# A change to a kernel

A Trainium2 kernel in raw Bass. Each change is traced through the code before it is run; then its result is given, and at the end why.

## The inputs

From the reference program:

~~~python
D_MODEL = 1024
BATCH = 1
SEQ = 2048
DEPTH = 1
D_MIX = D_MODEL
D_REC = D_MIX // 2
D_ATT = D_MIX - D_REC
N_LRU_BLOCKS = 8
LRU_BLOCK = D_REC // N_LRU_BLOCKS
LRU_C = 8.0
CONV_WIDTH = 4
HEAD_DIM = 64
N_HEADS = D_ATT // HEAD_DIM
DILATED_PATTERNS = ((128, 1), (512, 4), (2048, 16))
ROPE_THETA = 10000.0
NORM_EPS = 1e-6
NEG_INF = -1e30
D_IN_PROJ = 2 * D_REC + 4 * D_ATT
SPLIT_IDX = (D_REC, 2 * D_REC, 2 * D_REC + D_ATT, 2 * D_REC + 2 * D_ATT, 2 * D_REC + 3 * D_ATT)
DEPTH_2 = 2
GRID_W = 64
CTX_LEN = 256
BRANCH = 256
MIX_WIDTH = 4 * BRANCH
CONV_K = 3
ATT_HEADS = 4
ATT_KV_HEADS = 2
Q_BLOCK = 128
HG_HEADS = 4
HG_DK = BRANCH // HG_HEADS
HG_DV = BRANCH // HG_HEADS
HG_CHUNK = 64
FN_GROUPS = 4
FN_DIM = BRANCH // FN_GROUPS
EPS = 1e-6
IN_SPLITS = (256, 256, 256, 256,
             256, 128, 128, 256,
             256, 256, 256, 256, 256,
             256, 256)
IN_COLS = 3584
_drawn_inputs = setup_inputs
def setup_inputs(seed=0):
    out = dict(first_inputs(seed))
    for name, value in second_inputs(seed + 1).items():
        if name != "x":
            out[name + "_2"] = value
    return out
def setup_inputs(seed=0):
    import zlib
    import numpy as np
    out = dict(_drawn_inputs(seed))
    spreads = {}
    factors = {'conv_b': 3.954,
     'b_rg_a': 30.417,
     'b_rg_x': 8.0,
     'ctx_2': 8.0,
     'c_ctx_2': 8.0,
     'b_mod_2': 2.754,
     'q_norm_g_2': 8.0,
     'k_norm_g_2': 8.0,
     'hgrn_lb_2': 6.21,
     'hgrn_norm_g_2': 4.027}
    for name, (base, spread) in spreads.items():
        noise = np.random.default_rng([zlib.crc32(name.encode()), seed]).standard_normal(out[name].shape)
        drawn = base * np.exp(spread * noise) if base else spread * noise
        out[name] = __import__('jax').numpy.asarray(drawn.astype(out[name].dtype))
    for name, factor in factors.items():
        out[name] = (out[name] * factor).astype(out[name].dtype)
    return out
~~~

## The kernel

This version passes the check below. Parts that the changes do not touch are left out, as marked.

~~~python
from contextlib import ExitStack, contextmanager
import numpy as np
import concourse.bass as bass
from concourse import mybir
F32 = mybir.dt.float32
F32R = mybir.dt.float32r
I32 = mybir.dt.int32
ALU = mybir.AluOpType
ACT = mybir.ActivationFunctionType
AXX = mybir.AxisListType.X
P = 128
D = 1024
S = 2048
KT = D // P
NT = S // P
CH = 512
GC = 256
# ... lines 18 to 20 left out
CT = DREC // P
H1 = 8
HD = 64
# ... lines 24 to 29 left out
    def at(self, n):
        return self.base + n
class Env:
    def __init__(self, nc, A):
        self.nc, self.A = nc, A
# ... lines 35 to 39 left out
        self.free = []
        self.made = 0
    def sem(self, name):
        if name not in self.sems:
            if self.free:
                self.sems[name] = self.free.pop()
            else:
                self.made += 1
                self.sems[name] = Sem(self.stack.enter_context(self.nc.semaphore(f"{name}_{self.made}")))
        return self.sems[name]
    def retire(self, *names):
        self.free += [self.sems.pop(n) for n in names]
    @contextmanager
    def stage(self):
        before = set(self.sems)
        yield
        self.retire(*sorted(n for n in self.sems if n not in before and n not in LASTING))
    def sb(self, ctx, name, shape, dt=F32):
        self.n_names += 1
        return ctx.enter_context(self.nc.sbuf_tensor(f"{name}_{self.n_names}", shape, dt))
# ... lines 60 to 65 left out
    def load_groups(self, eng, upto):
        for g in range(self.loaded, min(upto, len(self.groups))):
# ... lines 68 to 70 left out
            eng.dma_start(self.wring[:, g % 2, :, :],
                          ap[:, c0:c0 + GC].rearrange("(k p) c -> p k c", p=P)).then_inc(self.sem(f"w_loaded{g % 2}").h, 16)
# ... lines 73 to 78 left out
        self.eng, self.sem, self.n = eng, sem, 0
# ... lines 80 to 85 left out
def stage_vectors(env, slots):
    nc, A = env.nc, env.A
# ... lines 88 to 95 left out
    place, tile, at = {}, 0, 0
# ... lines 97 to 102 left out
    env.place = place
# ... lines 104 to 106 left out
    with ExitStack() as ctx:
# ... lines 108 to 132 left out
        def _(pe):
# ... lines 134 to 138 left out
            pe.transpose(ps2[:, 0:NT], posf[:, :], env.ident[0:NT, 0:NT]).then_inc(tr.h, 1)
# ... lines 140 to 190 left out
        def _(act):
            load_mod_groups(env, act, 1, slots)
            act.wait_ge(ev.h, 1)
            act.activation(env.csilu[:, :], env.vcols[:, place["c"][0], 0:24], ACT.Silu).then_inc(env.sem("csilu").h, 1)
# ... lines 195 to 208 left out
MC = 512
# ... lines 210 to 215 left out
def stage_mod(env, slots, gate):
    nc, A = env.nc, env.A
    used, rc, bd, tn = env.sem("mod_w_used"), env.sem("mod_row"), env.sem("gate_row"), env.sem("mod_turned")
    with ExitStack() as ctx:
        row = env.sb(ctx, "mod_rows", [1, 4, MC])
# ... lines 221 to 224 left out
        pt = env.banks(ctx, "ps_cols", 1)[0]
        block = ctx.enter_context(nc.Block())
        @block.sync
        def _(sp):
            sp.dma_start(brow[:, :], A["b_ada"][:, 2 * D:].to_broadcast([P, D])).then_inc(bd.h, 16)
            sp.dma_start(mul[:, :], A["norm_post"].to_broadcast([P, D])).then_inc(bd.h, 16)
            env.load_groups(sp, env.next_group + 2)
        @block.tensor
        def _(pe):
# ... lines 234 to 238 left out
            pe.wait_ge(env.sem("csilu").h, 1)
# ... lines 240 to 248 left out
        def _(act):
            for g in range(4):
                act.wait_ge(used.h, g + 1)
                act.activation(row[:, g, :], ps[g][0:1, :], ACT.Copy).then_inc(rc.h, 1)
# ... lines 253 to 271 left out
def stage_norm(env, hT, pieces):
# ... lines 273 to 281 left out
    sq, ms, rs, xn, tb = env.sem("x_squared"), env.sem("x_mean"), env.sem("x_rstd"), env.sem("x_normed"), env.sem("x_turned")
# ... lines 283 to 285 left out
    with ExitStack() as ctx:
# ... lines 287 to 316 left out
        def _(pool):
            for i in range(len(tiles)):
                pool.wait_ge(ms.h, ms.at(i + 1))
                pool.tensor_tensor(st[:, 2, i:i + 1], st[:, 1, i:i + 1], env.mhalf[:, :], ALU.pow).then_inc(rs.h, 1)
        @block.vector
        def _(dve):
# ... lines 323 to 329 left out
            def mean(i):
                dve.wait_ge(sq.h, sq.at(i + 1))
                dve.tensor_scalar(st[:, 1, i:i + 1], st[:, 0, i:i + 1], 1.0 / D, EPS, ALU.mult, ALU.add).then_inc(ms.h, 1)
# ... lines 333 to 359 left out
    for s_, c_ in ((sq, n), (ms, n), (rs, n), (xn, n), (tb, 8 * g), (ev[0], 4 * g), (ev[1], 4 * g)):
        s_.base += c_
def stage_recurrent(env, hT, yaT, sumsq):
    nc, A = env.nc, env.A
    g0 = env.next_group
    NCH = S // CH
    xe, ge, cv, gm, sg = env.sem("xa_out"), env.sem("ga_out"), env.sem("conv_done"), env.sem("gate_mm"), env.sem("gate_act")
    pm_x, pm_g = env.sem("xa_mm"), env.sem("ga_mm")
    ab, sd, rt, ix, yd, y2, ss = (env.sem(n) for n in ("decay_done", "decay_sq", "root_done", "gated_in", "ya_done",
                                                       "ya_squared", "ya_summed"))
    with ExitStack() as ctx:
# ... lines 371 to 431 left out
        def _(act):
            chain = Link(act, env.sem("act_chain"))
            for c in range(CT):
# ... lines 435 to 458 left out
                act.activation(rr[:, :], yaT[:, c, :], ACT.Square).then_inc(y2.h, 1)
# ... lines 460 to 468 left out
        def _(dve):
            link = Link(dve, env.sem("dve_chain"))
            link(dve.memset(xp[:, 0:3], 0.0))
            cw, cb = env.cols("conv_w", 16), env.cols("conv_b", 4)
            for c in range(CT):
# ... lines 474 to 491 left out
                dve.tensor_tensor(yaT[:, c, :], mm_[:, :], gs[:, c % 2, :], ALU.mult).then_inc(yd.h, 1)
# ... lines 493 to 495 left out
    for s_, c_ in ((xe, CT * NCH), (ge, CT * NCH), (pm_x, CT * NCH), (pm_g, CT * NCH), (cv, CT), (gm, 2 * CT * NCH),
                   (sg, 2 * CT * NCH), (ab, 2 * CT), (sd, CT), (rt, CT), (ix, CT), (yd, CT), (y2, CT), (ss, CT)):
        s_.base += c_
    env.next_group += 4
def stage_qkvg(env, hT, QT, KTt, v_d, gb_d):
# ... lines 501 to 508 left out
    with ExitStack() as ctx:
# ... lines 510 to 514 left out
        pt = env.banks(ctx, "ps_qk", 2)
# ... lines 516 to 555 left out
        def _(act):
            def copy_turned(b):
                for pr in range(2):
# ... lines 559 to 562 left out
                    act.activation(dst, pt[n % 2][:, :], ACT.Copy, scale=-(HD ** -0.5) if g < 2 else 1.0).then_inc(tc.h, 1)
# ... lines 564 to 568 left out
            for u in range(4 * NT):
# ... lines 570 to 572 left out
                act.activation(vb[:, u % NRO, :], ps[u % 4][:, 0:GC], ACT.Copy if u < 2 * NT else ACT.Silu).then_inc(av.h, 1)
# ... lines 574 to 579 left out
        def _(dve):
            for r in range(4 * NT):
                t = r % NT
                src = ps[r % 4][:, 0:GC].rearrange("p (h a e) -> p h a e", a=2, e=HD // 2)
# ... lines 584 to 589 left out
                for h in range(2):
                    dve.tensor_tensor(a[:, :, h, :], src[:, :, h, :], env.cosF[:, t, h, None, :].to_broadcast(shp), ALU.mult)
                for h in range(2):
                    ins = dve.tensor_tensor(b[:, :, h, :], src[:, :, 1 - h, :],
                                            env.sinF[:, t, h, None, :].to_broadcast(shp), ALU.mult)
# ... lines 595 to 600 left out
                    pool.wait_ge(tq.h, tq.at(2 * ((r - NRN) // 4) + 2))
                pool.tensor_tensor(nat[:, r % NRN, :], ta[:, r % 2, :], tb[:, r % 2, :], ALU.add).then_inc(st.h, 1)
    for s_, c_ in ((mmd, UN), (av, 4 * NT), (rd, 4 * NT), (st, 4 * NT), (tq, 2 * NT), (tc, 2 * NT)):
        s_.base += c_
# ... lines 605 to 611 stand in the diff
        nblk = S // dil // P
        for t in range(NT):
            n, r = (t, 0) if dil == 1 else ((t // dil, t % dil) if nblk > 1 else (0, t))
            q = (P * dil * n + r, dil)
            w = 1 if n == 0 else 2
            kc0 = P * dil * (n - w + 1) + r
            vt = [t] if w == 1 else [t - dil if dil > 1 else t - 1, t]
            for hh in range(2):
                plan.append((p, t, hh, q, (kc0, dil), w, vt))
    U = len(plan)
    smm, sm_, ex, tm, tc0, tc1, pvm, pvc = (env.sem(n) for n in (
# ... lines 623 to 634 stand in the diff
        block = ctx.enter_context(nc.Block())
        @block.sync
        def _(sp):
            views = [v_d.rearrange("(t p) c -> p t c", p=P),
                     v_d.rearrange("(n i r) c -> i n (r c)", i=P, r=4),
                     v_d.rearrange("(i r) c -> i (r c)", r=16)]
            def load_v(p):
                if p == 2:
                    sp.wait_ge(pvm.h, pvm.at(2 * NT))
                dst = V[:, p % 2, :, :]
                if p == 1:
                    dst = dst.rearrange("i (n r) c -> i n (r c)", r=4)
# ... lines 647 to 655 stand in the diff
                sp.wait_ge(ex.h, ex.at(4 * (u + 1)))
                rows = res_d[p][q0:q0 + dil * (P - 1) + 1:dil, :]
# ... lines 658 to 665 stand in the diff
                p, t, hh, (q0, dil), (k0, _), w, vt = plan[u]
                if u >= 2:
                    pe.wait_ge(sm_.h, sm_.at(4 * (u - 1)))
                for odd in range(2):
                    for j in range(2):
                        pair, lo = 2 * hh + j, HD * odd
                        mm = pe.matmul(ps[2 * (u % 2) + odd][:, j * 2 * P:j * 2 * P + w * P],
                                       QT[lo:lo + HD, pair, q0:q0 + dil * (P - 1) + 1:dil],
                                       KTt[lo:lo + HD, pair, k0:k0 + dil * (w * P - 1) + 1:dil], start=True, stop=True)
                mm.then_inc(smm.h, 1)
            def turn(u):
                w = plan[u][5]
                pe.wait_ge(ex.h, ex.at(4 * (u + 1)))
                for b in range(2):
                    if u >= 1:
                        c = (tc0, tc1)[b]
                        pe.wait_ge(c.h, c.at(u))
                    for j in range(2):
                        for x in range(w):
                            mm = pe.transpose(pt[b][:, (j * w + x) * P:(j * w + x + 1) * P],
                                              pr[:, u % 2, 2 * b + j, x * P:(x + 1) * P], env.ident[:, :])
                    mm.then_inc(tm.h, 1)
            def values(u):
                p, t, hh, _, _, w, vt = plan[u]
                if u % (2 * NT) == 0:
                    pe.wait_ge(vl[p % 2].h, vl[p % 2].at(16 * (p // 2 + 1)))
                if u >= 2:
                    pe.wait_ge(pvc.h, pvc.at(u - 1))
                for b in range(2):
                    c = (tc0, tc1)[b]
                    pe.wait_ge(c.h, c.at(u + 1))
                    for j in range(2):
# ... lines 698 to 712 stand in the diff
        @block.vector
        def _(dve):
            def minima(u):
                p, t, hh, _, _, w, _ = plan[u]
                dve.wait_ge(smm.h, smm.at(u + 1))
                if u >= 2:
                    dve.wait_ge(tm.h, tm.at(2 * (u - 1)))
# ... lines 720 to 722 left out
                for b in range(2):
                    for j in range(2):
                        h = slot_head(hh, b, j)
                        dve.tensor_tensor_reduce(sc[:, u % 2, 2 * b + j, 0:w * P],
                                                 ps[2 * (u % 2) + b][:, j * 2 * P:j * 2 * P + w * P],
                                                 env.mask1[:, (2 - w) * P:2 * P], 1.0, 3e38, ALU.add, ALU.min,
                                                 res[:, (u // 2) % 2, H1 * HD + h:H1 * HD + h + 1]).then_inc(sm_.h, 1)
            def copies(u):
                p, t, hh, _, _, w, _ = plan[u]
# ... lines 732 to 743 stand in the diff
                    minima(u + 1)
                copies(u)
                if u >= 1:
                    keep(u - 1)
            keep(U - 1)
        @block.scalar
        def _(act):
            for u in range(U + 1):
                if u < U:
                    p, t, hh, _, _, w, _ = plan[u]
                    for b in range(2):
                        for j in range(2):
                            h = slot_head(hh, b, j)
                            act.wait_ge(sm_.h, sm_.at(4 * u + 2 * b + j + 1))
                            act.activation(pr[:, u % 2, 2 * b + j, 0:w * P], sc[:, u % 2, 2 * b + j, 0:w * P], ACT.Exp,
                                           bias=res[:, (u // 2) % 2, H1 * HD + h:H1 * HD + h + 1], scale=-1.0,
                                           accum_out=res[:, (u // 2) % 2, H1 * HD + H1 + h:H1 * HD + H1 + h + 1])\
                               .then_inc(ex.h, 1)
                if u >= 1:
                    v = u - 1
                    w = plan[v][5]
# ... lines 765 to 780 stand in the diff
    xld = [env.sem(f"o_x{i}") for i in range(NB)]
    order = [(kind, t - lag) for t in range(NT + 2) for kind, lag in (("y", 0), ("m", 2)) if 0 <= t - lag < NT]
    nth = {step: n + 1 for n, step in enumerate(order)}
    yb, tm, tc, mmd, st = (env.sem(n) for n in ("yb_done", "yb_turned", "yb_copied", "out_mm", "out_sum"))
# ... lines 785 to 788 left out
    with ExitStack() as ctx:
        wo = env.sb(ctx, "w_out", [P, KT, D])
        r = env.sb(ctx, "res_rows", [P, NB, 3, RW])
        gb = env.sb(ctx, "gb_rows", [P, NB, H1 * HD])
        xr = env.sb(ctx, "x_res", [P, NB, D])
        sm = env.sb(ctx, "smalls", [P, 2, 12, H1])
        ybn = env.sb(ctx, "yb_rows", [P, 2, H1 * HD])
        junk = env.sb(ctx, "junk", [P, 2, D])
        ybT = env.sb(ctx, "yb_t", [P, 2, 4, P])
# ... lines 798 to 804 stand in the diff
        pM = env.banks(ctx, "ps_mod2", 1)[0]
        pA = env.banks(ctx, "ps_oa", 2)
        pB = [env.banks(ctx, f"ps_ob{i}", 2) for i in range(2)]
        pT = env.banks(ctx, "ps_ybt", 1)
        block = ctx.enter_context(nc.Block())
# ... lines 810 to 815 stand in the diff
                        sp.wait_ge(yb.h, yb.at(t - NB + 1))
                    rows = slice(t * P, (t + 1) * P)
                    for p in range(3):
                        sp.dma_start(r[:, t % NB, p, :], res_d[p][rows, :]).then_inc(ld[t % NB].h, 16)
                    sp.dma_start(gb[:, t % NB, :], gb_d[rows, :]).then_inc(ld[t % NB].h, 16)
# ... lines 821 to 825 left out
                if t >= 3:
                    v = t - 3
                    sp.wait_ge(st.h, st.at(v + 1))
                    sp.dma_start(h_d[v * P:(v + 1) * P, :], mix[:, v % 2, :]).then_inc(hs[v % 2].h, 16)
            sp.wait_ge(gcs.h, gcs.at(2))
            for l in range(2):
                for v in range(2):
                    r0 = (2 * l + v) * KT
                    sp.dma_start(gate_d[l][v].rearrange("a (m p) -> (a m) p", p=P), grow[r0:r0 + KT, :]).then_inc(gdn.h, 16)
            for i in range(2):
                sp.wait_ge(hs[i].h, hs[i].at(16 * (NT // 2)))
            sp.wait_ge(gdn.h, gdn.at(64))
        @block.gpsimd
        def _(pool):
            pool.wait_ge(pw_in.h, pw_in.at(1))
            pool.tensor_tensor(rst[:, 1, :], rst[:, 0, :], env.mhalf[:, :].to_broadcast([P, NT]), ALU.pow).then_inc(ra.h, 1)
            for kind, t in order:
                c = 1 if kind == "y" else 4
                pool.wait_ge(pw_in.h, pw_in.at(1 + nth[kind, t]))
# ... lines 845 to 861 stand in the diff
                        pe.wait_ge(tc.h, tc.at(t))
                    for j in range(4):
                        mm = pe.transpose(pT[0][:, j * P:(j + 1) * P], ybn[:, t % 2, j * P:(j + 1) * P], env.ident[:, :])
                    mm.then_inc(tm.h, 1)
# ... lines 866 to 869 left out
                for part, (bank, freed, ago) in enumerate(((pA, pa, 1), (pB[v % 2], pb, 2))):
# ... lines 871 to 874 left out
                    for half in range(2):
                        for k in range(4):
                            lhs = yaT[:, k, v * P:(v + 1) * P] if part == 0 else ybT[:, v % 2, k, :]
                            mm = pe.matmul(bank[half][:, :], lhs, wo[:, 4 * part + k, half * CH:(half + 1) * CH],
                                           start=(k == 0), stop=(k == 3))
                    mm.then_inc(mmd.h, 1)
            pe.wait_ge(gcs.h, gcs.at(1))
            pe.transpose(pM[0:4 * KT, 2 * P:3 * P], gcol[:, :, :, :].rearrange("p l v m -> p (l v m)"), env.ident[:, :])\
# ... lines 883 to 900 stand in the diff
                    act.wait_ge(yb.h, yb.at(t + 1))
                    if t >= 1:
                        act.wait_ge(sqs.h, sqs.at(nth["y", t - 1]))
                    act.activation(junk[:, 0, 0:H1 * HD], ybn[:, t % 2, :], ACT.Square,
                                   accum_out=stt[:, t, 0:1]).then_inc(sqs.h, 1)
                    act.wait_ge(tm.h, tm.at(t + 1))
                    if t >= 2:
                        act.wait_ge(mmd.h, mmd.at(2 * (t - 1)))
                    act.activation(ybT[:, t % 2, :, :], pT[0][:, :].rearrange("p (a b) -> p a b", b=P), ACT.Copy)\
# ... lines 910 to 925 left out
        def _(dve):
            link = Link(dve, env.sem("dve_chain"))
            dve.tensor_scalar(rst[:, 0, :], sumsq[:, :], 1.0 / DREC, EPS, ALU.mult, ALU.add).then_inc(pw_in.h, 1)
# ... lines 929 to 933 left out
            for t in range(NT + 2):
                if t < NT:
# ... lines 936 to 956 left out
                    if t >= 2:
                        dve.wait_ge(tm.h, tm.at(t - 1))
# ... lines 959 to 962 left out
                if t >= 2:
# ... lines 964 to 972 left out
                    dve.tensor_scalar(stt[:, v, 4:5], stt[:, v, 3:4], 1.0 / D, EPS, ALU.mult, ALU.add).then_inc(pw_in.h, 1)
                    dve.wait_ge(pw.h, pw.at(nth["m", v]))
                    dve.wait_ge(xld[v % NB].h, xld[v % NB].at(16 * (v // NB + 1)))
# ... lines 976 to 982 stand in the diff
                                   .to_broadcast([P, 2, 24, 2]), ALU.add))
            gt, go = env.place["norm_g_2"]
            for l in range(2):
# ... lines 986 to 991 left out
            dve.tensor_copy(gcol[:, :, :, :], mc[:, :, 16:24, :].rearrange("p l m v -> p l v m")).then_inc(gcs.h, 1)
            dve.wait_ge(gtn.h, gtn.at(1))
            dve.tensor_copy(grow[:, :], pM[0:4 * KT, 2 * P:3 * P]).then_inc(gcs.h, 1)
# ... lines 995 to 1001 stand in the diff
CTX = 256
W = S + CTX
WT = W // P
CHUNKS = [(q * CH, CH) for q in range(S // CH)] + [(S, CTX)]
class Split:
    def __init__(self, env, ctx, hT, jobs, KS, NB):
        self.KS, self.NB = KS, NB
        self.env, self.hT, self.jobs, self.g0 = env, hT, jobs, env.next_group
# ... lines 1010 to 1012 left out
        self.wh = env.sb(ctx, "weights_high", [P, KT, GC], F32R)
        self.wl = env.sb(ctx, "weights_low", [P, KT, GC], F32R)
# ... lines 1015 to 1020 left out
        self.first = [min(x for x, (g, _) in enumerate(self.chunks) if g == gg) * (KT // KS) for gg in range(len(jobs))]
# ... lines 1022 to 1028 left out
        env, KS, NB = self.env, self.KS, self.NB
# ... lines 1030 to 1051 left out
    def scalar(self, act, take):
        env, KS, NB = self.env, self.KS, self.NB
        def weights(g):
            w = env.group_here(act, self.g0 + g)
            if g >= 1:
                act.wait_ge(self.stp.h, self.stp.at(self.first[g]))
# ... lines 1058 to 1060 left out
        def high(s):
# ... lines 1062 to 1065 left out
            act.activation(self.fh[:, s % NB, :, 0:n], self.hT[:, k0:k0 + KS, c0:c0 + n], ACT.Copy).then_inc(self.fhs.h, 1)
# ... lines 1067 to 1078 left out
    def vector(self, dve, take, beside=None):
        env, KS, NB = self.env, self.KS, self.NB
        def weights(g):
            w = env.wring[:, (self.g0 + g) % 2, :, :]
            if g >= 1:
                dve.wait_ge(self.stp.h, self.stp.at(self.first[g]))
# ... lines 1085 to 1113 left out
        for s_, c_ in ((self.fhs, n), (self.fls, n), (self.whs, 2 * g), (self.wls, 2 * g), (self.stp, n)):
            s_.base += c_
        for e, s_ in self.out.items():
# ... lines 1117 to 1146 left out
def stage_hgrn_scan(env, layer, d, hT, qT, vN, oT, out_ctx):
    nc, A = env.nc, env.A
# ... lines 1149 to 1156 left out
    (pj, sg, fl, pd, sc, up, cp, ca, tm, tc, um, su, om, oc, qs) = ([env.sem(f"{n}{pr}") for pr in range(2)] for n in SCAN_SEMS)
    ready = fl if layer == 1 else sg
    with ExitStack() as ctx:
# ... lines 1160 to 1186 left out
        def _(pe):
# ... lines 1188 to 1216 left out
            def turn(s, pr):
# ... lines 1218 to 1223 left out
                mm.then_inc(tm[pr].h, 1)
# ... lines 1225 to 1271 left out
        def _(act):
            def sigmoids(s, pr):
                n = steps[s][1]
                act.wait_ge(pj[pr].h, pj[pr].at(s + 1))
                if s >= 2:
                    act.wait_ge(tm[pr].h, tm[pr].at(s - 1))
# ... lines 1278 to 1295 left out
            for pr, s, ph in slots():
# ... lines 1297 to 1301 left out
                if ph == 8:
                    act.wait_ge(tm[pr].h, tm[pr].at(s + 1))
# ... lines 1304 to 1403 left out
        for s_, c_ in ((pj, NSTEP), (sg, 2 * NSTEP), (fl, 2 * NSTEP if layer == 1 else 0), (pd, 7 * NSTEP), (sc, 8 * NSTEP),
                       (up, 8 * NSTEP), (cp, 6 * NSTEP), (ca, 2 * NSTEP), (tm, NSTEP), (tc, NSTEP), (um, NSTEP), (su, WT),
                       (om, NSTEP), (oc, NSTEP), (qs, NSTEP)):
# ... lines 1407 to 1456 left out
    for s_ in (sq, mm_, rt, rc, sd, yo):
        s_.base += len(units)
def stage_qkv2(env, layer, hT, q_d, room, spare, KA, KB, VN, qtiles):
    nc, A = env.nc, env.A
# ... lines 1461 to 1463 left out
    NQ, NK = 3, 4
# ... lines 1465 to 1468 left out
    with ExitStack() as ctx:
# ... lines 1470 to 1473 left out
        take, at = {}, 0
# ... lines 1475 to 1481 left out
        pt = env.banks(ctx, "ps_k", NK)
# ... lines 1483 to 1485 left out
        def _(sp):
            sp.dma_start(cs[:, :, :, :], A["k_axial"]).then_inc(ld.h, 16)
            sp.dma_start(gn[:, 0, :], A["q_norm_g_2"][layer:layer + 1, :].to_broadcast([P, HD])).then_inc(ld.h, 16)
            sp.dma_start(gn[:, 1, :], A["k_norm_g_2"][layer:layer + 1, :].to_broadcast([P, HD])).then_inc(ld.h, 16)
# ... lines 1490 to 1527 left out
        def _(act):
            def high(u):
# ... lines 1530 to 1540 left out
                act.activation(KA[HD:P, 1, ts], pt[t % NK][HD:P, P:2 * P], ACT.Copy).then_inc(kh.h, 1)
# ... lines 1542 to 1556 left out
        def _(dve):
# ... lines 1558 to 1575 left out
            for u, (g, t, nh) in enumerate(units):
# ... lines 1577 to 1586 left out
                dve.tensor_tensor(v3(nn), ps[u % 4][:, 0:w].rearrange("p (h e) -> p h e", e=HD),
                                  ss[:, 2, u, 0:nh, None].to_broadcast([P, nh, HD]), ALU.mult).then_inc(nrm.h, 1)
# ... lines 1589 to 1625 left out
    for s_, c_ in ((mmd, NU), (nrm, NU), (rp, NU), (st, NU), (sq, NU), (mn, NU), (pw, NU), (vv, WT), (tq, WT), (kh, 2 * WT),
                   (kl, WT), (ld, 48), *((qs[i], 16 * len(range(i, qtiles, NQ))) for i in range(NQ))):
        s_.base += c_
    env.next_group += 2
def stage_attend(env, hT, q_d, room, KA, KB, VN, aT, spare, with_ctx, zchunks):
# ... lines 1631 to 1634 left out
    G = len(groups)
    slots = [(g, j) for g, (_, _, nk) in enumerate(groups) for j in range(nk)]
    N = len(slots)
    first = [slots.index((g, 0)) for g in range(G)] + [N]
# ... lines 1639 to 1654 left out
        at = [1 + x * (nk - 3) // n for x in range(n)]
# ... lines 1656 to 1659 left out
    mxm, mxr, mc, mt, mr = (env.sem(n) for n in ("max_mm", "max_part", "max_ready", "max_turned", "max_row"))
    sm, ex, pvm = env.sem("score_mm"), env.sem("prob_exp"), env.sem("pv_mm")
# ... lines 1662 to 1664 left out
    with ExitStack() as ctx:
# ... lines 1666 to 1669 left out
        pT = [own[:, :, :], ring[:, 0, :, :], ring[:, 1, :, :]]
# ... lines 1671 to 1680 left out
        pM = pair("ps_max")
# ... lines 1682 to 1696 left out
        def _(pe):
            wz = env.group_here(pe, g0)
            def turn_q(g, t):
# ... lines 1700 to 1704 left out
                elif g >= 1:
                    pe.wait_ge(mr.h, mr.at(2 * g))
# ... lines 1707 to 1721 left out
            def turn_max(g, t):
                pe.wait_ge(mc.h, mc.at(2 * g + t + 1))
                if t == 1:
                    pe.wait_ge(mr.h, mr.at(2 * g + 1))
# ... lines 1726 to 1731 left out
            def scores(s):
                g, j = slots[s]
                ks = slice((groups[g][1] + j) * P, (groups[g][1] + j + 1) * P)
                if s >= 2:
                    pe.wait_ge(ex.h, ex.at(s - 1))
# ... lines 1737 to 1744 left out
                if j == 0:
                    pe.wait_ge(mr.h, mr.at(2 * g + 2))
# ... lines 1747 to 1750 left out
            def values(s):
                g, j = slots[s]
                pe.wait_ge(ex.h, ex.at(s + 1))
# ... lines 1754 to 1761 left out
                mm.then_inc(pvm.h, 1)
            def total(g):
                if g + 2 < G:
                    pe.wait_ge(qb.h, qb.at(2 * g + 5))
                elif g + 1 < G:
                    pe.wait_ge(mr.h, mr.at(2 * G))
                else:
                    pe.wait_ge(ow.h, ow.at(g))
                pe.wait_ge(pa.h, pa.at(sums[first[g + 1] - 1]))
# ... lines 1771 to 1818 left out
        def _(act):
            def high(g, t):
                act.wait_ge(qt.h, qt.at(2 * g + t + 1))
                if g >= 2:
                    act.wait_ge(sm.h, sm.at(first[g - 1]))
                act.activation(QA[g % 2][:, :, :, t * P:(t + 1) * P],
                               px[:, :].rearrange("p (v i c) -> p v i c", v=2, i=2), ACT.Copy).then_inc(qa.h, 1)
            def row(g, t):
                act.wait_ge(mt.h, mt.at(2 * g + t + 1))
                if g >= 2:
                    act.wait_ge(sm.h, sm.at(first[g - 1]))
                act.activation(QB[g % 2][HD:HD + 1, :, :, t * P:(t + 1) * P],
                               px[HD:HD + 1, :].rearrange("p (v i c) -> p v i c", v=2, i=2), ACT.Copy, scale=-1.0)\
                   .then_inc(mr.h, 1)
# ... lines 1833 to 1845 left out
            for s, (g, j) in enumerate(slots):
                act.wait_ge(sm.h, sm.at(s + 1))
                if s >= 3:
                    act.wait_ge(pvm.h, pvm.at(s - 2))
                    act.wait_ge(pa.h, pa.at(sums[s - 2 if slots[s - 3][1] == 0 else s - 3]))
                act.activation(pT[s % 3], sT[s % 2][:, :, :], ACT.Exp, scale=HD ** -0.5).then_inc(ex.h, 1)
                if j == 0 and g >= 1:
                    act.wait_ge(pvm.h, pvm.at(s))
# ... lines 1854 to 1860 left out
            act.wait_ge(pvm.h, pvm.at(N))
# ... lines 1862 to 1865 left out
        def _(pool):
            n = 0
            for s, (g, j) in enumerate(slots):
                if j == 0:
                    continue
                pool.wait_ge(ex.h, ex.at(s + 1))
                if j == 1 and g >= 2:
                    pool.wait_ge(dn.h, dn.at(g - 1))
                for kv in range(2):
# ... lines 1875 to 1877 left out
                    pool.tensor_tensor(acc[g % 2][:, kv, :], before, pT[s % 3][:, kv, :], ALU.add).then_inc(pa.h, 1)
# ... lines 1879 to 1934 left out
    for s_, c_ in ((ql, 32 * G), (qt, 2 * G), (qa, 2 * G), (qb, 2 * G), (mxm, T), (mxr, T), (mc, 2 * G), (mt, 2 * G), (mr, 2 * G),
                   (sm, N), (ex, N), (pvm, N), (pa, sums[N - 1]), (dn, G), (rc, G), (oc, G), (og, G), (ow, G), (zm, NZ), (ze, NZ)):
        s_.base += c_
    env.next_group += 1
def stage_fourier(env, hT, uT, yT, with_ctx, zt_d):
    nc, A = env.nc, env.A
# ... lines 1941 to 1947 left out
    ml = [env.sem(f"dft_loaded{i}") for i in range(3)]
# ... lines 1949 to 1953 left out
    with ExitStack() as ctx:
# ... lines 1955 to 1967 left out
        def _(sp):
# ... lines 1969 to 1972 left out
            for b in range(NB):
                if b >= 3:
                    sp.wait_ge(b_mm.h, b_mm.at(b - 2))
                sp.dma_start(m16[:, b % 3, :, :], A["k_dft_16"][b]).then_inc(ml[b % 3].h, 16)
# ... lines 1977 to 1991 left out
        def _(pe):
# ... lines 1993 to 2015 left out
            def first_points(b):
                pe.wait_ge(a_ev.h, a_ev.at(b + 1))
                pe.wait_ge(a_ed.h, a_ed.at(b + 1))
                pe.wait_ge(ml[b % 3].h, ml[b % 3].at(16 * (b // 3 + 1)))
# ... lines 2020 to 2022 left out
                pe.matmul(pb[b % 2][:, :], m16[:, b % 3, 1, :], a[:, b % 2, 0:2 * GC], start=False, stop=True).then_inc(b_mm.h, 1)
# ... lines 2024 to 2118 left out
    for s_, c_ in ((mmd, len(units)), (ev, len(units)), (a_mm, NA), (a_ev, NA), (a_ed, NA), (b_mm, NB), (b_ev, NB),
                   (c_mm, NB + x), (c_ev, 8 + 2 * x), (cl, 48)):
# ... lines 2121 to 2128 left out
def stage_conv(env, layer, hT, yT, with_ctx):
    nc = env.nc
    chunks = CHUNKS if with_ctx else CHUNKS[:-1]
    N = len(chunks)
# ... lines 2133 to 2208 left out
def stage_output2(env, yT, w_ap, pieces, final):
    nc, A = env.nc, env.A
# ... lines 2211 to 2215 left out
    mmd, gd, ad, sq, ms, pw, fn = (env.sem(n) for n in ("out_mm", "out_gated", "out_added", "fin_sq", "fin_mean", "fin_rstd", "fin_done"))
    last = fn if final else ad
    whs, wls, yhs, yls = (env.sem(n) for n in ("w_high", "w_low", "y_high", "y_low"))
    with ExitStack() as ctx:
# ... lines 2220 to 2233 left out
        def _(sp):
# ... lines 2235 to 2243 left out
            for i, (_, _, _, _, gd_) in enumerate(pieces):
                sp.dma_start(g_[:, i, :], gd_.to_broadcast([P, D])).then_inc(gl.h, 16)
            if final:
                sp.dma_start(fg[:, :], A["final_g_2"].rearrange("(a d) -> a d", a=1).to_broadcast([P, D])).then_inc(gl.h, 16)
            for i in range(NTI + 1):
# ... lines 2249 to 2253 left out
                if i >= 1:
                    v = i - 1
                    src, dst, t, col, gi = tiles[v]
                    sp.wait_ge(last.h, last.at(v + 1))
# ... lines 2258 to 2276 left out
        def _(dve):
# ... lines 2278 to 2291 left out
            for i, (src, dst, t, col, gi) in enumerate(tiles):
# ... lines 2293 to 2304 left out
                if final:
                    dve.wait_ge(sq.h, sq.at(i + 1))
                    dve.tensor_scalar(st[:, 1, i:i + 1], st[:, 0, i:i + 1], 1.0 / D, EPS, ALU.mult, ALU.add).then_inc(ms.h, 1)
# ... lines 2308 to 2330 left out
        if final:
            @block.gpsimd
            def _(pool):
                for i in range(NTI):
                    pool.wait_ge(ms.h, ms.at(i + 1))
                    pool.tensor_tensor(st[:, 2, i:i + 1], st[:, 1, i:i + 1], env.mhalf[:, :], ALU.pow).then_inc(pw.h, 1)
    f = NTI if final else 0
    for s_, c_ in (*((x, 48 if i in (2, 3) else 32) for i, x in enumerate(wl)), (whs, KT), (wls, KT), (yhs, NTI), (yls, NTI), (gl, 16 * (len(pieces) + (1 if final else 0))), (mmd, NTI), (gd, NTI), (ad, NTI), (sq, f), (ms, f),
                   (pw, f), (fn, f)):
# ... lines 2340 to 2344 left out
def stage_gqa(env, layer, hT, q_d, room, spare, VN, aT, qtiles, with_ctx, zchunks):
    with ExitStack() as ctx:
        KA = env.sb(ctx, "k_split", [P, 2, W], F32R)
        KB = env.sb(ctx, "k_high_ones", [P, 2, W], F32R)
        with env.stage():
            stage_qkv2(env, layer, hT, q_d, room, spare, KA, KB, VN, qtiles)
        with env.stage():
            stage_attend(env, hT, q_d, room, KA, KB, VN, aT, spare, with_ctx, zchunks)
def program(nc, A, upto=99, layers=(0, 1), skip1=False):
    env = Env(nc, A)
    env.next_group = 0
    with env.stack:
        top = env.stack
        env.cols = lambda key, n: env.vcols[:, env.place[key][0], env.place[key][1]:env.place[key][1] + n]
        env.ident = env.sb(top, "ident", [P, P])
        env.vcols = env.sb(top, "vcols", [P, 2, P])
        env.ones = env.sb(top, "ones", [P, P])
        env.mhalf = env.sb(top, "minus_half", [P, 1])
        env.levmask = env.sb(top, "level_masks", [P, 2, 6, P // 2], mybir.dt.uint8)
        env.headmean = env.sb(top, "head_mean", [P, P])
        env.eps = env.sb(top, "eps", [P, 1])
        env.lb = env.sb(top, "lower_bounds", [P, 3, 2, 2])
        env.csilu = env.sb(top, "c_silu", [P, 24])
        env.wring = env.sb(top, "weight_ring", [P, 2, KT, GC])
# ... lines 2369 to 2374 stand in the diff
        env.groups += [(A["w_in"][0], c) for c in (0, 512, 256, 768, 2048, 2304, 2560, 2816, 1024, 1280, 1536, 1792)]
        for l in layers:
            env.groups += [(A["w_in_2"][l], c) for c in (1792, 2560, 2816, 2048, 2304, 1024, 1280, 1536, 3072, 3328, 256, 512, 0, 768)]
        with ExitStack() as one:
# ... lines 2379 to 2382 left out
            gate = env.sb(one, "gate1", [P, D])
            yaT = env.sb(one, "ya_t", [P, CT, S])
            sumsq = env.sb(one, "ya_sumsq", [P, NT])
            with ExitStack() as pr:
                hT = env.sb(pr, "h_t", [P, KT, S])
                with ExitStack() as tables:
                    env.cosF = env.sb(tables, "cos", [P, NT, 2, 32])
                    env.sinF = env.sb(tables, "sin", [P, NT, 2, 32])
                    slots = [hT[:, :, i * MC:(i + 1) * MC] for i in range(4)]
                    slots += [yaT[:, 2 * i:2 * i + 2, :].rearrange("p a (b c) -> p (a b) c", c=MC) for i in range(2)]
                    stage_vectors(env, slots)
                    stage_mod(env, slots, gate)
                    env.retire("gate_row", "mod_row", "mod_turned", "mod_w_used", *(f"mod_w{g}" for g in range(MG)))
                    m = env.mods["one"]
                    stage_norm(env, hT, [(A["x"][0], NT, 0, (m[:, 0, 0, :], m[:, 0, 1, :]))])
                    stage_recurrent(env, hT, yaT, sumsq)
                    with ExitStack() as qk:
# ... lines 2400 to 2410 stand in the diff
        q_d = nc.dram_tensor("q_rows", [W, 4 * P], F32, kind="Internal").ap()
        h1_d = nc.dram_tensor("h1_rows", [S, D], F32, kind="Internal").ap()
        c1_d = nc.dram_tensor("c1_rows", [CTX, D], F32, kind="Internal").ap()
        rows = [(h_d, A["ctx_2"][0]), (h1_d, c1_d)]
        for l in layers:
            tag = f"l{l}"
            h_in, c_in = rows[l]
            with ExitStack() as lay:
# ... lines 2419 to 2421 left out
                hT = env.sb(feat, "h_t", [P, KT, W])
# ... lines 2423 to 2426 left out
                vN = yT[:, 2:4, :].rearrange("p a (t c) -> p (a t) c", c=GC)
                with env.stage():
                    stage_norm(env, hT, [(h_in, NT, 0, (m[:, 0, 0, :], m[:, 0, 1, :])),
# ... lines 2430 to 2449 left out
def constants():
    i = np.arange(P)
    ident = np.eye(P, dtype=np.float32)
# ... lines 2453 to 2500 left out
    arrays, A = {}, {}
# ... lines 2502 to 2504 left out
        A[name] = nc.dram_tensor(f"in_{name}_dram", a.shape, mybir.dt.from_np(a.dtype), kind="ExternalInput").ap()
# ... lines 2506 to 2509 left out
~~~

## The check

Each version is built for the chip and then run in the instruction-level simulator with its race detector on. The run must end, and the outputs must be finite and agree with the reference within bounds. A version can fail by a data race, a semaphore race, a deadlock, NaN or inf, wrong values, a read of memory that it has not written, or a refusal by the build. The simulator fills memory that was never written with NaN and refuses most reads of bytes that still belong to an earlier tile. The race detector takes semaphore waits and drains, with what follows from them, as order. Queue order serves between TensorE's matmuls and transposes, except in the row-tile case below; on another engine it does not order a compute instruction's write after an earlier compute instruction's read, whatever the distance. It also counts as data races, when nothing orders them, two engines on one PSUM bank and 32-partition quadrant, reads included; two matmuls from different row tiles of one tiling mode into one bank and quadrant; and two Pool instructions in which different Q7 cores both read or both write the same 16 partitions, the cores being counted from each operand's start partition. A wait on an engine's compute instruction covers its earlier compute instructions. Most reads of SBUF or PSUM bytes last written under another tensor's name are refused, padding included.

## Change 1, to the kernel above

~~~diff
--- before.py
+++ after.py
@@ -605,7 +605,7 @@
     for i in range(NRO):
         dv[i].base += 16 * (4 * NT // NRO)
     env.next_group += 8
-def stage_dilated(env, vspace, QT, KTt, v_d, res_d):
+def stage_dilated(env, vspace, QT, KTt, v_d, res_d, mod_d):
     nc = env.nc
     plan = []
     for p, (window, dil) in enumerate(PATTERNS):
@@ -623,12 +623,22 @@
         "score_mm", "score_min", "prob_exp", "prob_turned", "prob_copied_act", "prob_copied_dve", "pv_mm", "pv_copied"))
     vl = [env.sem("v_loaded0"), env.sem("v_loaded1")]
     rs = [env.sem("res_stored0"), env.sem("res_stored1")]
+    MH = 2 * 2 * (3 * D // GC)
+    assert 2 * MH == U
+    NM = 3
+    ml = [env.sem(f"mod2_w{i}") for i in range(NM)]
+    mu, mk, cw = env.sem("mod2_used"), env.sem("mod2_kept"), env.sem("mod2_vectors")
+    ms = [env.sem("mod2_stored0"), env.sem("mod2_stored1")]
     with ExitStack() as ctx:
         V = vspace[:, :, :].rearrange("p (b x) s -> p b (x s)", b=2).rearrange("p b (t c) -> p b t c", c=H1 * HD)
         sc = env.sb(ctx, "scores", [P, 2, 4, 2 * P])
         pr = sc
-        pT = env.wring[:, 0, :, :].rearrange("p (a x) c -> p a (x c)", a=2).rearrange("p a (j k) -> p a j k", k=P)
+        pT = [a[:, :, :, :].rearrange("p t a e -> p (t a e)").rearrange("p (j k) -> p j k", k=P) for a in (env.cosF, env.sinF)]
         res = env.sb(ctx, "result", [P, 2, RW])
+        free = env.wring[:, :, :, :].rearrange("p g k c -> p (g k c)")
+        mw = free[:, 0:NM * 4 * GC].rearrange("p (s k c) -> p s k c", s=NM, c=GC)
+        cvec = free[:, NM * 4 * GC:NM * 4 * GC + KT * P].rearrange("p (k v c) -> p k v c", v=2, c=P // 2)
+        mrow = env.sb(ctx, "mod2_rows", [HD + 1, 2, GC])
         ps = env.banks(ctx, "ps_score", 4)
         pt = env.banks(ctx, "ps_pt", 2)
         pv = env.banks(ctx, "ps_pv", 2)
@@ -647,9 +657,27 @@
                 if p == 2:
                     dst = dst.rearrange("i r c -> i (r c)")
                 sp.dma_start(dst, views[p]).then_inc(vl[p % 2].h, 16)
+            def load_mod(x):
+                if x >= NM:
+                    sp.wait_ge(mu.h, mu.at(x - NM + 1))
+                l, c = divmod(x // 2, MH // 4)
+                sp.dma_start(mw[:, x % NM, :, :], env.A["w_mod_2"][l][(x % 2) * D // 2:(x % 2 + 1) * D // 2, c * GC:(c + 1) * GC]
+                             .rearrange("(k p) c -> p k c", p=P)).then_inc(ml[x % NM].h, 16)
+            def store_mod(y):
+                l, c = divmod(y, MH // 4)
+                sp.wait_ge(mk.h, mk.at(4 * y + 4))
+                for v in range(2):
+                    sp.dma_start(mod_d[l:l + 1, 2 * c:2 * c + 2, v, :],
+                                 mrow[HD * v:HD * v + 1, y % 2, :].rearrange("p (m c) -> p m c", c=P)).then_inc(ms[y % 2].h, 16)
             load_v(0)
+            for x in range(NM):
+                load_mod(x)
             load_v(1)
             for u in range(1, U, 2):
+                if u // 2 >= 1 and u // 2 + NM - 1 < MH:
+                    load_mod(u // 2 + NM - 1)
+                if u // 2 >= 3 and u // 2 % 2 == 1:
+                    store_mod(u // 4 - 1)
                 p, t, hh, (q0, dil), *_ = plan[u]
                 tile = u // 2
                 sp.wait_ge(pvc.h, pvc.at(u + 1))
@@ -658,8 +686,10 @@
                 sp.dma_start(rows, res[:, tile % 2, :]).then_inc(rs[tile % 2].h, 16)
                 if u == 2 * NT + 3:
                     load_v(2)
+            store_mod(MH // 2 - 1)
             for i in range(2):
                 sp.wait_ge(rs[i].h, rs[i].at(16 * (U // 4)))
+                sp.wait_ge(ms[i].h, ms[i].at(32 * MH // 4))
         @block.tensor
         def _(pe):
             def scores(u):
@@ -698,15 +728,28 @@
                         head = 2 * (2 * hh + j) + b
                         for x in range(w):
                             mm = pe.matmul(pv[u % 2][:, (head % 4) * HD:(head % 4 + 1) * HD],
-                                           pT[:, u % 2, 4 * b + j * w + x, :], V[:, p % 2, vt[x], head * HD:(head + 1) * HD],
+                                           pT[u % 2][:, 4 * b + j * w + x, :], V[:, p % 2, vt[x], head * HD:(head + 1) * HD],
                                            start=(x == 0), stop=(x == w - 1))
                 mm.then_inc(pvm.h, 1)
+            def modulate(u):
+                x = u // 2
+                if u % 2 == 0:
+                    pe.wait_ge(ml[x % NM].h, ml[x % NM].at(16 * (x // NM + 1)))
+                if u >= 2:
+                    pe.wait_ge(pvc.h, pvc.at(u - 1))
+                for i, k in enumerate((2 * (u % 2), 2 * (u % 2) + 1)):
+                    mm = pe.matmul(pv[u % 2][:, GC:2 * GC], cvec[:, 4 * (x % 2) + k, :, :].rearrange("p v c -> p (v c)"),
+                                   mw[:, x % NM, k, :], start=(i == 0), stop=(i == 1))
+                if u % 2:
+                    mm.then_inc(mu.h, 1)
+            pe.wait_ge(cw.h, cw.at(1))
             scores(0)
             scores(1)
             for u in range(U):
                 turn(u)
                 if u + 2 < U:
                     scores(u + 2)
+                modulate(u)
                 values(u)
         def slot_head(hh, b, j):
             return 2 * (2 * hh + j) + b
@@ -732,12 +775,23 @@
                 dve.wait_ge(tm.h, tm.at(2 * u + 2))
                 if u >= 2:
                     dve.wait_ge(pvm.h, pvm.at(u - 1))
-                dve.tensor_copy(pT[:, u % 2, 4:4 + 2 * w, :], pt[1][:, 0:2 * w * P].rearrange("p (a b) -> p a b", b=P))\
+                dve.tensor_copy(pT[u % 2][:, 4:4 + 2 * w, :], pt[1][:, 0:2 * w * P].rearrange("p (a b) -> p a b", b=P))\
                    .then_inc(tc1.h, 1)
             def keep(u):
                 _, _, hh, _, _, _, _ = plan[u]
                 dve.wait_ge(pvm.h, pvm.at(u + 1))
+                y = u // 4
+                row, got = mrow[:, y % 2, :], pv[u % 2][0:HD + 1, GC:2 * GC]
+                if u % 4:
+                    dve.wait_ge(mk.h, mk.at(u))
+                    dve.tensor_tensor(row, row, got, ALU.add).then_inc(mk.h, 1)
+                else:
+                    if y >= 2:
+                        dve.wait_ge(ms[y % 2].h, ms[y % 2].at(32 * (y // 2)))
+                    dve.tensor_copy(row, got).then_inc(mk.h, 1)
                 dve.tensor_copy(res[:, (u // 2) % 2, hh * 4 * HD:(hh + 1) * 4 * HD], pv[u % 2][:, 0:4 * HD]).then_inc(pvc.h, 1)
+            dve.tensor_copy(cvec[:, :, :, :], env.csilu[:, 8:24].rearrange("p (v k) -> p k v", v=2)[:, :, :, None]
+                            .to_broadcast([P, KT, 2, P // 2])).then_inc(cw.h, 1)
             minima(0)
             for u in range(U):
                 if u + 1 < U:
@@ -765,16 +819,16 @@
                     act.wait_ge(tm.h, tm.at(2 * v + 1))
                     if v >= 2:
                         act.wait_ge(pvm.h, pvm.at(v - 1))
-                    act.activation(pT[:, v % 2, 0:2 * w, :], pt[0][:, 0:2 * w * P].rearrange("p (a b) -> p a b", b=P),
+                    act.activation(pT[v % 2][:, 0:2 * w, :], pt[0][:, 0:2 * w * P].rearrange("p (a b) -> p a b", b=P),
                                    ACT.Copy).then_inc(tc0.h, 1)
-    for s_, c_ in ((smm, U), (sm_, 4 * U), (ex, 4 * U), (tm, 2 * U), (tc0, U), (tc1, U), (pvm, U), (pvc, U),
+    for s_, c_ in (*((ml[i], 16 * len(range(i, MH, NM))) for i in range(NM)), (mu, MH), (mk, U), (cw, 1), (ms[0], 8 * MH), (ms[1], 8 * MH),
+                   (smm, U), (sm_, 4 * U), (ex, 4 * U), (tm, 2 * U), (tc0, U), (tc1, U), (pvm, U), (pvc, U),
                    (vl[0], 32), (vl[1], 16), (rs[0], 16 * (U // 4)), (rs[1], 16 * (U // 4))):
         s_.base += c_
-def stage_output1(env, yaT, sumsq, res_d, gb_d, gate, h_d, gate_d):
+def stage_output1(env, yaT, sumsq, res_d, gb_d, gate, h_d, gate_d, mod_d):
     nc, A = env.nc, env.A
-    LG = 3 * D // GC
-    MG2 = 2 * LG
-    md, mu = [env.sem(f"mod2_w{i}") for i in range(4)], env.sem("mod2_used")
+    NR = 2 * 3 * KT * 2
+    md, mu = env.sem("mod2_loaded"), env.sem("mod2_turned")
     gcs, gtn, gdn = env.sem("mod2_gate_cols"), env.sem("mod2_gate_turned"), env.sem("gate_stored")
     NB = 3
     ld = [env.sem(f"o_rows{i}") for i in range(NB)]
@@ -798,7 +852,7 @@
         mix = env.sb(ctx, "mix", [P, 2, D])
         stt = env.sb(ctx, "stats", [P, NT, 8])
         rst = env.sb(ctx, "ya_rstd", [P, 2, NT])
-        mw = env.sb(ctx, "mod_weights", [P, 4, KT, GC])
+        mr = env.sb(ctx, "mod2_rows", [NR, P])
         mc = env.sb(ctx, "mod_cols", [P, 2, 24, 2])
         gcol = env.sb(ctx, "gate_cols", [P, 2, 2, KT])
         grow = env.sb(ctx, "gate_rows", [4 * KT, P])
@@ -810,6 +864,7 @@
         @block.sync
         def _(sp):
             sp.dma_start(wo[:, :, :], A["w_out"][0].rearrange("(k p) c -> p k c", p=P)).then_inc(env.sem("wo_loaded").h, 16)
+            sp.dma_start(mr[:, :], mod_d.rearrange("l m v p -> (l m v) p")).then_inc(md.h, 16)
             for t in range(NT + 3):
                 if t < NT:
                     if t >= NB:
@@ -845,17 +900,9 @@
                 pool.tensor_tensor(stt[:, t, c + 1:c + 2], stt[:, t, c:c + 1], env.mhalf[:, :], ALU.pow).then_inc(pw.h, 1)
         @block.tensor
         def _(pe):
-            def modulate(g):
-                pe.wait_ge(md[g % 4].h, md[g % 4].at(16 * (g // 4 + 1)))
-                for m in range(2):
-                    o = 2 * (2 * g + m)
-                    for k in range(KT):
-                        mm = pe.matmul(pM[:, o:o + 2], mw[:, g % 4, k, m * P:(m + 1) * P], env.csilu[:, 8 + k:24:8],
-                                       start=(k == 0), stop=(k == KT - 1))
-                mm.then_inc(mu.h, 1)
+            pe.wait_ge(md.h, md.at(16))
+            pe.transpose(pM[:, 0:NR], mr[:, :], env.ident[0:NR, 0:NR]).then_inc(mu.h, 1)
             for t in range(NT + 1):
-                for g in range(3 * t // 2, min(MG2, 3 * (t + 1) // 2)):
-                    modulate(g)
                 if t < NT:
                     pe.wait_ge(yb.h, yb.at(t + 1))
                     if t >= 1:
@@ -883,18 +930,7 @@
               .then_inc(gtn.h, 1)
         @block.scalar
         def _(act):
-            def load_mod(g):
-                if g >= 4:
-                    act.wait_ge(mu.h, mu.at(g - 3))
-                l, c = divmod(g, LG)
-                act.dma_start(mw[:, g % 4, :, :], A["w_mod_2"][l][:, c * GC:(c + 1) * GC].rearrange("(k p) c -> p k c", p=P))\
-                   .then_inc(md[g % 4].h, 16)
-            for g in range(3):
-                load_mod(g)
             for t in range(NT + 2):
-                for g in range(3 * t // 2, min(MG2, 3 * (t + 1) // 2)):
-                    if g + 3 < MG2:
-                        load_mod(g + 3)
                 if t < NT:
                     act.wait_ge(mn.h, mn.at(t + 1))
                     act.activation(sm[:, t % 2, 4:7, :], sm[:, t % 2, 1:4, :], ACT.Exp).then_inc(wx.h, 1)
@@ -976,7 +1012,7 @@
                     link(dve.scalar_tensor_tensor(out=mix[:, v % 2, :], in0=mix[:, v % 2, :], scalar=stt[:, v, 5:6],
                                                   in1=gate[:, :], op0=ALU.mult, op1=ALU.mult))
                     dve.tensor_tensor(mix[:, v % 2, :], mix[:, v % 2, :], xr[:, v % NB, :], ALU.add).then_inc(st.h, 1)
-            dve.wait_ge(mu.h, mu.at(MG2))
+            dve.wait_ge(mu.h, mu.at(1))
             bt, bo = env.place["b_mod_2"]
             link(dve.tensor_tensor(mc[:, :, :, :], pM[:, 0:96].rearrange("p (l m v) -> p l m v", l=2, v=2),
                                    env.vcols[:, bt, bo:bo + 48].rearrange("p (l m) -> p l m", l=2)[:, :, :, None]
@@ -995,7 +1031,7 @@
             link.close()
     for s_, c_ in ((yb, NT), (tm, NT), (tc, NT), (mmd, 2 * NT), (st, NT), (ra, 1), (pa, 2 * NT), (pb, 2 * NT), (mn, NT),
                    (wx, NT), (sqs, 2 * NT), (pw_in, 2 * NT + 1), (pw, 2 * NT), (hs[0], 16 * (NT // 2)), (hs[1], 16 * (NT // 2)),
-                   (mu, MG2), (gcs, 2), (gtn, 1), (gdn, 64), *((x, 16 * MG2 // 4) for x in md),
+                   (mu, 1), (md, 16), (gcs, 2), (gtn, 1), (gdn, 64),
                    *((ld[i], 64 * len(range(i, NT, NB))) for i in range(NB)),
                    *((xld[i], 16 * len(range(i, NT, NB))) for i in range(NB))):
         s_.base += c_
@@ -2369,6 +2405,7 @@
         env.mods = {t: env.sb(top, f"mod_{t}", [P, 2, 2, KT]) for t in ("one", "l0", "l1")}
         v_d = nc.dram_tensor("v_rows", [S, H1 * HD], F32, kind="Internal").ap()
         gb_d = nc.dram_tensor("gb_rows", [S, H1 * HD], F32, kind="Internal").ap()
+        mod_d = nc.dram_tensor("mod_rows", [2, 3 * KT, 2, P], F32, kind="Internal").ap()
         res_d = [nc.dram_tensor(f"res{p}", [S, RW], F32, kind="Internal").ap() for p in range(3)]
         gate_d = [[nc.dram_tensor(f"gate{l}{v}", [1, D], F32, kind="Internal").ap() for v in range(2)] for l in range(2)]
         h_d = A["out"] if upto == 1 else nc.dram_tensor("h_rows", [S, D], F32, kind="Internal").ap()
@@ -2400,11 +2437,11 @@
                         QT = env.sb(qk, "q_t", [P, 4, S])
                         KTt = env.sb(qk, "k_t", [P, 4, S])
                         stage_qkvg(env, hT, QT, KTt, v_d, gb_d)
-                        stage_dilated(env, hT, QT, KTt, v_d, res_d)
-            stage_output1(env, yaT, sumsq, res_d, gb_d, gate, h_d, gate_d)
+                        stage_dilated(env, hT, QT, KTt, v_d, res_d, mod_d)
+            stage_output1(env, yaT, sumsq, res_d, gb_d, gate, h_d, gate_d, mod_d)
         if upto == 1:
             return
-        env.retire("mod2_w0", "mod2_w1", "mod2_w2", "mod2_w3", "mod2_used", "mod2_gate_cols", "mod2_gate_turned", "gate_stored", "xa_out", "ga_out", "conv_done", "gate_mm", "gate_act", "xa_mm", "ga_mm", "decay_done", "decay_sq",
+        env.retire("mod2_w0", "mod2_w1", "mod2_w2", "mod2_used", "mod2_kept", "mod2_vectors", "mod2_stored0", "mod2_stored1", "mod2_loaded", "mod2_turned", "mod2_gate_cols", "mod2_gate_turned", "gate_stored", "xa_out", "ga_out", "conv_done", "gate_mm", "gate_act", "xa_mm", "ga_mm", "decay_done", "decay_sq",
                    "root_done", "gated_in", "score_mm", "score_min", "prob_exp", "prob_turned",
                    "prob_copied_act", "prob_copied_dve", "pv_mm", "pv_copied")
         zt_d = nc.dram_tensor("t2_rows", [P, 16, 2 * GC], F32, kind="Internal").ap()
~~~

### Trace

1. The diff in order.
 - `stage_dilated` takes `mod_d`. New names: `MH`, `NM = 3`, semaphores `ml[0..2]`, `mu`, `mk`, `cw`, `ms[0..1]`.
 - `pT` moves from `wring[:, 0]` to `cosF`/`sinF`. `wring` becomes `mw` (3 slots) plus `cvec`. New SBUF `mrow [65, 2, 256]`.
 - Sync queue: `load_mod`, `store_mod`, calls in the loop, final waits on `ms`.
 - PE: `modulate(u)` into `pv[u % 2][:, 256:512]` before `values(u)`; `values` reads the new `pT`.
 - DVE: `keep` gains a copy or add into `mrow`; a `cvec` fill at the start. DVE and ACT write the new `pT`. Bases are extended.
 - `stage_output1`: the weight ring, PE `modulate` and ACT `load_mod` go; one DMA fills `mr [96, 128]` and one transpose fills `pM[:, 0:96]`; `mu.at(1)` replaces `mu.at(MG2)`.
 - `program`: DRAM `mod_d [2, 24, 2, 128]`, new arguments, new retire list.

2. Shapes. `MH = 2*2*12 = 48`; `U = 3*16*2 = 96`, so the assert holds. `free` has 2*8*256 = 4096 words; `mw` takes 3*4*256 = 3072 and `cvec` 8*128 = 1024, which fill it exactly. `cosF` is `[P, 16, 2, 32]`, 1024 words, hence 8 blocks of 128 for `pT[0]`. The largest index is `4*1 + 1*2 + 1 = 7`. All views fit.

3. Who else owns these bytes? `cosF` and `sinF` were last used in `stage_qkvg`; its Block ends before this one, and `stage_dilated` is called inside `with ExitStack() as tables`. Could `wring` hold a prefetched group? The first stack has 12 groups; group 12 would go to slot 0 before group 13 goes to slot 1, and slot 0 was overwritten by the old `pT`. No live prefetch is consistent with that. The views keep the tensors' own names.

4. Arithmetic of `modulate`. `x = u // 2`, and unit u takes two k-tiles: u = 0 gives k 0,1; u = 1 gives 2,3; u = 2,3 (x = 1) give `cvec` 4..7. The slot is loaded from rows `(x % 2)*512` onward, so slot row k is global tile `4*(x % 2) + k`. It matches. `cvec[:, k, v, :]` reads `csilu` column `8 + 8v + k`, the set the removed `csilu[:, 8 + k:24:8]` took. The stationary operand is 128 columns, 64 copies of each vector: output rows 0..63 are v = 0, rows 64..127 v = 1. `got` takes rows 0..64 and the stores take rows 0 and 64. Last: u = 95, x = 47, y = 23, l = 1, c = 11. Correct.

5. PSUM bits. Does `start` in `values` spoil the sum in the upper half of the bank? The Trainium skill's PSUM page says the first matmul of a group clears bits over the bank, not data. `modulate(u)` closes its two-matmul group before `values(u)` issues, and nothing accumulates there afterwards; the four tiles are summed in SBUF instead. Both kinds use K = 128, so no row-tile mix arises in this bank.

6. Bank ordering. PE `modulate(u)` waits `pvc.at(u - 1)`, which is `keep(u - 2)`. In `keep`, the `mrow` operation precedes the `res` copy that increments `pvc`, so the wait covers both reads. DVE reads after `pvm.at(u + 1)`, later than both PE writers. u = 0,1 have no predecessor. No collision.

7. `mw` ring. `load_mod(3)` waits `mu.at(1)`, incremented by `modulate(1)`, the last read of slot 0. PE at u = 6 waits `ml[0].at(32)`. One load per slot is in flight, since load x+3 follows the use of x. Calls: initial 0, 1, 2; then u = 3 gives 3, and u = 91 gives 47. All 48 are issued; 16 per slot, 256 on each semaphore, which is the base increment.

8. `mrow`. At u = 0 a copy makes mk 1; u = 1 waits mk 1, adds, and so on. Row 0 is complete at mk 4; `store_mod(0)` waits `mk.at(4)`. y = 2 (u = 8) reuses slot 0 after `ms[0].at(32)`, the two DMAs of store 0. y = 22 waits 352, eleven stores. Could increments of a later store meet that? Store y+2 needs `mk` values that follow this wait, so no. Earlier DVE reads of the slot are ordered through `mk` and `ms`. Stores: u = 7 gives 0, u = 11 gives 1, u = 95 gives 22, and 23 after the loop; 12*32 = 384 = `8*MH` = `32*MH//4`.

9. Deadlock? `keep(8)` needs store 0, issued in the sync iteration u = 7 before its `pvc.at(8)` wait, after `load_mod(5)` waiting `mu.at(3)`, i.e. `modulate(5)`. Iteration 5 waits only `pvc.at(6)`. PE at u = 2x needs load x, issued in iteration 2x-3, which follows `pvc.at(2x - 4)`; all earlier than unit 2x. At u = 35, `load_v(2)` waits `pvm.at(32)`, already past. The `cvec` fill is the first DVE instruction and PE waits `cw` before scores, so no cycle forms.

10. Operand legality. The add takes one SBUF and one PSUM input, within the skill's limit of one PSUM tensor input for VectorE, both from partition 0. The `cvec` fill has three free dims with a zero last step on a source. `mrow` store: source `[1, 2, 128]`, destination `mod_d[l:l+1, 2c:2c+2, v, :]`, the same shape. Partition 64 for a DMA source is plain dim 0.

11. `stage_output1`. `mod_d` is wholly written: 2*12 stores of two m's for both v. Sync waits both `ms` to 384 before the Block ends. `mr` rows are (l m v), so transposed column `2*(24l + m) + v` equals the old `o + v`. K = 96 with `ident[0:96, 0:96]`. PE waits `md.at(16)` on a DMA that has no wait before it.

12. Removed waits. DVE now waits `mu.at(1)`: `pM` has no other PE writer until the gate transpose, which waits `gcs.at(1)`, set after DVE read `pM[:, 0:96]`. The ACT waits on `mu` only guarded the removed ring; the printed ACT accesses to `ybT`, `pT` and `junk` keep `mmd`, `tm` and `sqs`. Lines 910 to 925 are left out, but they lie outside the diff. Bases: `mu` 1, `md` 16. The retire list names every new semaphore and drops `mod2_w3`.

13. Space in `stage_dilated`, bytes per partition. Top small tensors ident 512, vcols 1024, ones 512, levmask 768, headmean 512, csilu 96, lb 48, mhalf and eps 8, mods 384: 3864. `wring` 16384: 20248. gate 4096, yaT 32768, sumsq 64: 57176. hT 65536, cos and sin 8192: 130904. QT and KTt 65536: 196440. sc 8192: 204632. res with RW = 528 as its columns suggest, 4224: 208856. mask1 at 256 words, 1024: 209880. mrow 2048: 211928. Against about 208 KiB = 212992 it leaves some 1064 bytes before padding. Lines 2379 to 2382 are left out and could hold another small tensor, so this is tight though under on the printed lines. `stage_output1` shrinks by 32 KiB less 512.

14. Weighing. Every new wait, count and index closes. The riskiest new access is the reuse of `pv`'s upper half beside `values`, closed by `pe.wait_ge(pvc.h, pvc.at(u - 1))`. The remaining doubt is the SBUF total, about 1 KiB under the limit. The forecast is a pass.

Verdict before the run: it passes the check (chance of passing: 82 in 100).

### Result

The version passed the check. It also gave the right result on a Trainium2 chip.

## Why change 1 passed

A near version failed with a data race:

~~~text
PsumBankConflict: PSUM bank conflict (core 0): DVE READ(ps_pv0_70) and the earlier PE WRITE(ps_pv0_70) both use PSUM bank 6, partitions 0-31, and nothing orders them: the earlier instruction is PE instruction #1731 and engine DVE is only synchronized with PE instructions through #1725.
Prior Instruction I-4335 :  PE Matmult out=[dt.float32@ps_pv0_70_set+256:[[512, 128], [1, 256]]] in=[dt.float32@weight_ring_10_set+768:[[4096, 128], [1, 256]], dt.float32@weight_ring_10_set+3456:[[4096, 128], [1, 128]]] start_tensor_calc=False stop_tensor_calc=False tile_size=(128, 128) tile_position=(0, 0)  update:S[mod2_used_73]++1
[cut]
~~~

From that version to this one (the hunks that bear on the fault; 2 others are left out):

~~~diff
--- before.py
+++ after.py
@@ -733,13 +733,12 @@
                 mm.then_inc(pvm.h, 1)
             def modulate(u):
-                x, y = u // 2, u // 4
+                x = u // 2
                 if u % 2 == 0:
                     pe.wait_ge(ml[x % NM].h, ml[x % NM].at(16 * (x // NM + 1)))
-                if u % 4 == 0 and y >= 2:
-                    pe.wait_ge(mk.h, mk.at(y - 1))
-                for k in (2 * (u % 2), 2 * (u % 2) + 1):
-                    first, last = k == 0 and x % 2 == 0, k == 3 and x % 2 == 1
-                    mm = pe.matmul(pv[y % 2][:, GC:2 * GC], cvec[:, 4 * (x % 2) + k, :, :].rearrange("p v c -> p (v c)"),
-                                   mw[:, x % NM, k, :], start=first, stop=last, skip_group_check=True)
+                if u >= 2:
+                    pe.wait_ge(pvc.h, pvc.at(u - 1))
+                for i, k in enumerate((2 * (u % 2), 2 * (u % 2) + 1)):
+                    mm = pe.matmul(pv[u % 2][:, GC:2 * GC], cvec[:, 4 * (x % 2) + k, :, :].rearrange("p v c -> p (v c)"),
+                                   mw[:, x % NM, k, :], start=(i == 0), stop=(i == 1))
                 if u % 2:
                     mm.then_inc(mu.h, 1)
@@ -782,10 +781,14 @@
                 _, _, hh, _, _, _, _ = plan[u]
                 dve.wait_ge(pvm.h, pvm.at(u + 1))
+                y = u // 4
+                row, got = mrow[:, y % 2, :], pv[u % 2][0:HD + 1, GC:2 * GC]
+                if u % 4:
+                    dve.wait_ge(mk.h, mk.at(u))
+                    dve.tensor_tensor(row, row, got, ALU.add).then_inc(mk.h, 1)
+                else:
+                    if y >= 2:
+                        dve.wait_ge(ms[y % 2].h, ms[y % 2].at(32 * (y // 2)))
+                    dve.tensor_copy(row, got).then_inc(mk.h, 1)
                 dve.tensor_copy(res[:, (u // 2) % 2, hh * 4 * HD:(hh + 1) * 4 * HD], pv[u % 2][:, 0:4 * HD]).then_inc(pvc.h, 1)
-            def keep_mod(y):
-                dve.wait_ge(mu.h, mu.at(2 * y + 2))
-                if y >= 2:
-                    dve.wait_ge(ms[y % 2].h, ms[y % 2].at(32 * (y // 2)))
-                dve.tensor_copy(mrow[:, y % 2, :], pv[y % 2][0:HD + 1, GC:2 * GC]).then_inc(mk.h, 1)
             dve.tensor_copy(cvec[:, :, :, :], env.csilu[:, 8:24].rearrange("p (v k) -> p k v", v=2)[:, :, :, None]
                             .to_broadcast([P, KT, 2, P // 2])).then_inc(cw.h, 1)
@@ -797,6 +800,4 @@
                 if u >= 1:
                     keep(u - 1)
-                if u % 4 == 3:
-                    keep_mod(u // 4)
             keep(U - 1)
         @block.scalar
~~~

The easiest place to break is the upper half of each `pv` bank: PE writes columns `GC:2 * GC` there while DVE reads the same bank. Under the check, two engines on one bank and quadrant need an order, even at different columns; the PSUM page calls such an overlap a collision on the chip.

The near version chose `pv[y % 2]`, so four successive units wrote one bank, while `keep` still read `pv[u % 2][:, 0:4 * HD]` after waiting only for `pvm`. Its message names a Matmult that updates `mod2_used` and writes `ps_pv0_70` at +256. Its operands, +768 (slot 0, k 3) and +3456 (`cvec` block 3), fit `modulate(1)`, likely against `keep(0)`. DVE synchronized only through #1725 fits the last transpose of `turn(1)`, which `copies(1)` waits for; four score matmuls and two of `modulate(1)` reach #1731.

Here `modulate(u)` uses `pv[u % 2]` after `pe.wait_ge(pvc.h, pvc.at(u - 1))`, so `keep(u - 2)` has finished with that bank. Its `mrow` read precedes the copy that increments `pvc`, and `pvm` covers the reverse direction.

The near version also kept a sum open across `values`, whose `start` clears the bank's bits (PSUM page); the message reports only the race, so that run does not show this second fault. The passing version adds the parts in SBUF instead.

The trace in hindsight. The forecast was right. Step 6 decided it, with step 5 closing the cleared-bits risk.

Step 9 is false in "Iteration 5 waits only `pvc.at(6)`": that iteration first calls `load_mod(4)`, which waits `mu.at(2)`. That is `modulate(3)`, so no cycle follows. Step 5 is false in "the four tiles are summed in SBUF": `mrow` sums four partial products covering eight k-tiles.

The space sum in step 13 recounts to 211928, about 1,000 under about 208 KiB. It rested on left-out lines and a guessed `RW`; the pass settles that the build fits. Step 3 inferred the absence of a live prefetch from the old `pT`; the run raised no fault there. The chip result was right as well.

To carry over. When extra matmuls are placed in the unused columns of a PSUM bank that another engine drains, check that they use the bank of the unit being filled, wait for that bank's last drain, and keep no sum open across a `start` on the same quadrants of that bank.
